# A change to a kernel

A Trainium2 kernel in Tile for eight cores. Each change is traced through the code before it is run; then its result is given, and at the end why.

## The inputs

From the reference program:

~~~python
D_MODEL = 2048
BATCH = 1
SEQ = 256
DEPTH = 1
D_MIX = D_MODEL
D_FOX = D_MIX // 2
D_HGRN = D_MIX - D_FOX
FOX_HEADS = 8
FOX_HEAD_DIM = D_FOX // FOX_HEADS
HGRN_EXPAND = 128
HGRN_HEADS = D_HGRN // HGRN_EXPAND
HGRN_DV = D_HGRN // HGRN_HEADS
D_FF = 5632
CONV_WIDTH = 3
PLE_DIM = 256
Q_BLOCK = 128
CHUNK = 64
EPS = 1e-6
OFF_FOX_K = D_FOX
OFF_FOX_V = 2 * D_FOX
OFF_FOX_F = 3 * D_FOX
OFF_HG_Q = OFF_FOX_F + FOX_HEADS
OFF_HG_F = OFF_HG_Q + D_HGRN
OFF_HG_I = OFF_HG_F + D_HGRN
OFF_HG_G = OFF_HG_I + D_HGRN
N_IN = OFF_HG_G + D_HGRN
kernel_name = 'fox_hgrn2_parallel_hybrid_block'
_drawn_inputs = setup_float32
def setup_float32(seed: int = 0) -> dict:
    key = jax.random.key(0)
    ks = jax.random.split(key, 20)
    f32 = jnp.float32
    def nrm(k, shape, fan_in):
        return jax.random.normal(k, shape, f32) * fan_in ** -0.5
    def gain(k, shape):
        return 1.0 + 0.01 * jax.random.normal(k, shape, f32)
    return {
        'x': jax.random.normal(ks[0], (BATCH, SEQ, D_MODEL), f32),
        'p': jax.random.normal(ks[1], (DEPTH, BATCH, SEQ, PLE_DIM), f32),
        'g_mix_pre': gain(ks[2], (DEPTH, D_MODEL)),
        'w_in': nrm(ks[3], (DEPTH, D_MODEL, N_IN), D_MODEL),
        'b_fox_f': jax.random.uniform(ks[4], (DEPTH, FOX_HEADS), f32, minval=1.0, maxval=4.0),
        'w_hgrn_lb': 0.1 * jax.random.normal(ks[5], (DEPTH, D_HGRN), f32),
        'g_hgrn_out': gain(ks[6], (DEPTH, HGRN_DV)),
        'w_out': nrm(ks[7], (DEPTH, D_MIX, D_MODEL), D_MIX),
        'g_mix_post': gain(ks[8], (DEPTH, D_MODEL)),
        'g_ffn_pre': gain(ks[9], (DEPTH, D_MODEL)),
        'w_up': nrm(ks[10], (DEPTH, D_MODEL, 2 * D_FF), D_MODEL),
        'conv_w': nrm(ks[11], (DEPTH, CONV_WIDTH, 2 * D_FF), CONV_WIDTH),
        'conv_b': 0.01 * jax.random.normal(ks[12], (DEPTH, 2 * D_FF), f32),
        'w_down': nrm(ks[13], (DEPTH, D_FF, D_MODEL), D_FF),
        'g_ffn_post': gain(ks[14], (DEPTH, D_MODEL)),
        'g_ple_in': gain(ks[15], (DEPTH, D_MODEL)),
        'w_ple_gate': nrm(ks[16], (DEPTH, D_MODEL, D_MODEL), D_MODEL),
        'w_ple_proj': nrm(ks[17], (DEPTH, PLE_DIM, D_MODEL), PLE_DIM),
        'g_ple_post': gain(ks[18], (DEPTH, D_MODEL)),
    }
def setup_float32(seed=0):
    import zlib
    import numpy as np
    out = dict(_drawn_inputs(seed))
    spreads = {}
    factors = {'g_mix_pre': 3.495,
     'g_hgrn_out': 34.377,
     'g_mix_post': 35.768,
     'g_ffn_pre': 40.4,
     'conv_b': 41.867,
     'g_ffn_post': 184.293,
     'g_ple_in': 175.018,
     'g_ple_post': 200.0}
    for name, (base, spread) in spreads.items():
        noise = np.random.default_rng([zlib.crc32(name.encode()), seed]).standard_normal(out[name].shape)
        drawn = base * np.exp(spread * noise) if base else spread * noise
        out[name] = __import__('jax').numpy.asarray(drawn.astype(out[name].dtype))
    for name, factor in factors.items():
        out[name] = (out[name] * factor).astype(out[name].dtype)
    return out
def setup_inputs():
    return {k: jnp.asarray(v).astype(jnp.bfloat16) for k, v in setup_float32(0).items()}
~~~

## The kernel

This version passes the check below. Parts that the changes do not touch are left out, as marked.

~~~python
import numpy as np
import concourse.bass as bass
from concourse import mybir
from concourse.libnrt import PhysicalAddress, get_dma_mask_from_physical, logical_to_physical_core_id
ACTF = mybir.ActivationFunctionType
ALU = mybir.AluOpType
AX = mybir.AxisListType
BF = mybir.dt.bfloat16
HF = mybir.dt.float16
F32 = mybir.dt.float32
EPS = 1e-6
D = 2048
G8 = [list(range(8))]
HS = (64, 32, 16, 8, 4, 2, 1)
def input_shard_spec():
    a = ("core_a", "core_b", "hbm")
    c = ("hbm", "core_a", "core_b")
    return {
        "x": (None, None, "hbm"),
        "w_in": (None, "hbm", None),
        "g_mix_pre": (None, "hbm"),
        "w_out": (None, None, c),
        "w_down": (None, a, None),
        "w_ple_gate": (None, None, c),
        "w_ple_proj": (None, None, c),
        "g_mix_post": (None, c),
        "g_ffn_pre": (None, c),
        "g_ffn_post": (None, c),
# ... lines 29 to 31 left out
def _constants():
    t = np.arange(128)
    s = t[:, None]
    cols = [s > t]
    for h in HS:
        mid = t - t % (2 * h) + h - 1
        lower = (t % (2 * h)) < h
        cols.append(np.where(lower, (s > t) & (s <= mid), (s > mid) & (s <= t)))
    cols.append(s <= t)
    s32, t32 = np.arange(128)[:, None] % 32, np.arange(32)[None, :]
    for h in HS[2:]:
        same = (s32 // (2 * h)) == (t32 // (2 * h))
        cols.append(same & (s32 % (2 * h) < h) & (t32 % (2 * h) >= h))
    cols.append(s32 == t32)
    cols.append(np.where(s < t, -1e30, 0.0))
    return np.concatenate(cols, axis=1).astype(mybir.dt.np(BF))
def kernel(tc, ins, outs):
    nc = tc.nc
    pid = nc.sync.partition_id()
    E = mybir.EngineType
    with (
        tc.sbuf_pool(name="sb", bufs=1) as sb,
        tc.sbuf_pool(name="wk", bufs=2) as wk,
        tc.psum_pool(name="ps", bufs=1) as pp,
        tc.manual_schedule(engines={E.PE, E.Activation, E.DVE, E.Pool, E.SP}),
    ):
        _body(tc, nc, ins, outs, pid, sb, wk, pp)
def _body(tc, nc, ins, outs, pid, sb, wk, pp):
    act, vec, pool, pe, sp = nc.scalar, nc.vector, nc.gpsimd, nc.tensor, nc.sync
    share = {"fs00": "Yh0", "fs01": "Yf0", "fs10": "Yh1", "fs11": "Yf1", "fr00": "w_k", "fr01": "w_hg",
             "fr10": "w_v", "fr11": "x", "HP0": "w_hf", "HP1": "w_hq", "OT0": "EK", "OT1": "EQ", "HG": "EB",  "w_mx": "hT",
             "w_g": "w_o", "aT0": "prod", "uc0": "cst", "cb0": "snd0", "cb1": "snd1", "cb2": "snd2",
             "mg_m0": "r_hf", "mg_m1": "r_hq", "h_m0": "gg", "h_m1": "ge", "mg_f0": "r_k", "mg_f1": "r_hg",
             "h_f0": "r_v", "h_f1": "r_if", "t_z0": "gs", "t_z1": "ro", "u_z0": "r_q", "u_z1": "rB", "z0": "zt", "z1": "ab",
             "t_q": "t_hq", "t_k": "t_hq", "t_hg": "t_hq"}
    def S(name, shape, dt=BF):
        return sb.tile(shape, dt, name=name, tag=share.get(name, name))
    def W(name, shape, dt=BF):
        return wk.tile(shape, dt, name=name)
    def P(bank, name, shape, dt=F32):
        return pp.tile(shape, dt, name=name, tag=f"b{bank}")
    def mm(out, lhsT, rhs, start, stop):
        return pe.matmul(out, lhsT, rhs, start=start, stop=stop, skip_group_check=True)
    def after(inst, other):
        tc.add_manual_dep(inst.ins, other.ins.name,
                          mybir.DependencyInfo(mybir.DependencyClass.Sync, mybir.DependencyReason.DATA),
                          reason="placed by hand")
# ... lines 79 to 81 left out
    def rsqrt(out, ssum, n):
        act.activation(out, ssum, ACTF.Ln, scale=1.0 / n, bias=epst[:])
        act.activation(out, out, ACTF.Exp, scale=-0.5)
    pair = pid // 2
    x = S("x", [128, 2, 1024])
    xsrc = ins["x"][0].rearrange("(a p) f -> p a f", p=128)
    for a in range(2):
        act.dma_start(out=x[:, a, :], in_=xsrc[:, a, :])
    act.preload_act_table_set("natural_log_exp_and_others")
    gv = S("gv", [13, 128])
    sp.dma_start(out=gv[0:8, :], in_=ins["g_mix_pre"][0].rearrange("(k f) -> k f", f=128))
    const = nc.inline_tensor(_constants(), name="mix_consts")
    cst = S("cst", list(const.shape))
    c_seg = cst[:, 0:1024]
    c_pre = cst[:, 1024:1152]
    c_msk = cst[:, 1152:1344]
    c_cau = cst[:, 1344:1472]
    win = ins["w_in"][0].rearrange("(kt p) n -> p kt n", p=128)
    def load_in(name, off, gate=None, n=256):
        t = S(name, [128, 8, n])
        d = sp.dma_start(out=t[:, :, 0:256], in_=win[:, :, bass.ds(pair * 256 + off, 256)])
        if gate is not None:
            after(d, gate)
        return t
    w_hf = load_in("w_hf", 4104)
    w_hq = load_in("w_hq", 3080)
    mine = {e: e.partition_id() % 2 for e in (act, vec)}
    other = {e: (e.partition_id() + 1) % 2 for e in (act, vec)}
    ident = S("ident", [128, 128])
    pool.memset(ident[:], 1.0)
    pool.affine_select(ident[:], ident[:], pattern=[[1, 128]], base=0, channel_multiplier=-1,
                       compare_op=ALU.is_equal, fill=0.0)
    identf = S("identf", [128, 128], F32)
    pool.tensor_copy(identf[:], ident[:])
    identh = S("identh", [128, 128], HF)
    pool.tensor_copy(identh[:], ident[:])
    onec = S("onec", [128, 256])
    pool.memset(onec[:], 1.0)
    c_one = onec[:, 0:128]
    onef = S("onef", [128, 128], F32)
    pool.memset(onef[:], 1.0)
    def warm(bank, n):
        pw = P(bank, "pwarm", [128, 256])
        for _ in range(n):
            mm(pw[:], c_one, onec[:], True, True)
    AT = S("AT", [128, 2, 128], HF)
    pool.memset(AT[:], 0.0)
    Yh = [S(f"Yh{b}", [128, 8, 128], HF) for b in range(2)]
    Yf = [S(f"Yf{b}", [128, 8, 128], HF) for b in range(2)]
    STm = [S(f"STm{b}", [128, 8, 3], F32) for b in range(2)]
    H = [S(f"H{b}", [128, 8, 256], HF) for b in range(2)]
    fs = [[S(f"fs{b}{p}", [128, 8, 128]) for p in range(2)] for b in range(2)]
    def gather(cc, sem, dst, src):
        send(cc, sem, dst, src)()
    def send(cc, sem, dst, src):
        inc = cc.remote_dma_broadcast_einops(dst, src, remote_sem=sem, repeat="R p f -> S p R f")
        return lambda: cc.wait_inc(sem, inc, acquire=[dst])
    names = ("ss", "hf", "hq", "if", "q", "k", "hg", "v")
    width = {"ss": 2, "if": 258}
    recv = {n: S("r_" + n, [128, width.get(n, 256)], F32) for n in names}
    flat = [t[:] for t in Yh + Yf] + [STm[0][:], STm[1][:], H[0][:], H[1][:]] + [recv[n][:] for n in names]
    with tc.collective(replica_groups=G8, shared_outs=flat, sems=len(flat)) as cc:
        def sendbuf(n):
            w = width.get(n, 256)
            return sb.tile([128, w], F32, name="s_" + n, tag=f"snd{names.index(n) % 3}")
        def swap(n, src):
            sem = cc.sems[8 + names.index(n)]
            for arm in tc.SwitchCoreId([mybir.EngineType.Pool], n=128):
                dst = logical_to_physical_core_id(arm.logical ^ 1, arm.node_id_4, trn_type="TRN2")
                pa = PhysicalAddress.from_phys(dst)
                cc.remote_dma(recv[n][:], src[:], remote_sem=sem, pid=pa.pnc, routing_id=pa.rid,
                              dma_engine_mask=get_dma_mask_from_physical(arm.pa.phys, dst))
            cc.wait_inc(sem, 16, acquire=[recv[n][:]])
        ss = S("ss", [128, 2, 2], F32)
        s0 = S("s0", [128, 2], F32)
        rx = S("rx", [128, 2], F32)
        warm(5, 9)
        pg = P(6, "pg", [128, 8], BF)
        pe.transpose(pg[:], gv[0:8, :], ident[0:8, 0:8])
# ... lines 161 to 164 left out
        def evac(g):
            a, k0 = g // 2, 4 * (g % 2)
            o = hT_[:, k0 : k0 + 4, 128 * a : 128 * a + 128]
            if g != 1:
                vec.tensor_tensor(o, ptx[g][:], gT[:, k0 : k0 + 4].unsqueeze(2).to_broadcast([128, 4, 128]), ALU.mult)
            else:
                for k in range(4):
                    act.activation(o[:, k, :], ptx[g][:, k, :], ACTF.Copy, scale=gT[:, k0 + k : k0 + k + 1])
        for a in range(2):
            for kt in range(8):
                pe.transpose(ptx[2 * a + kt // 4][:, kt % 4, :], x[:, a, 128 * kt : 128 * kt + 128], ident[:])
        def square(a):
            ja = S(f"ja{a}", [128, 512])
            jv = S(f"jv{a}", [128, 512])
            act.activation(ja[:], x[:, a, 0:512], ACTF.Square, accum_out=ss[:, a, 0:1])
            return vec.scalar_tensor_tensor(jv[:], x[:, a, 512:1024], 1.0, x[:, a, 512:1024], ALU.mult, ALU.mult,
                                            accum_out=ss[:, a, 1:2])
# ... lines 182 to 192 left out
        def tokmajor(bank, name, w, hook=None):
            ps = P(bank, name, [128, 2, 256])
            for b in range(2):
                if b and hook:
                    hook()
                for kt in range(8):
                    m = mm(ps[:, b, :], hT[kt][:, 128 * b : 128 * b + 128], w[:, kt, 0:256], b == 0 and kt == 0, kt == 7)
            return ps, m
        def featmajor(bank, name, w):
            ps = P(bank, name, [128, 2, 256])
            for h in range(2):
                for kt in range(8):
                    m = mm(ps[:, h, :], w[:, kt, 128 * h : 128 * h + 128], hT[kt], h == 0 and kt == 0, kt == 7)
            return ps, m
        def tok(ps, e, which, b=None):
            c = bass.ds(which[e] * 128, 128)
            return ps[:, :, c] if b is None else ps[:, b, c]
        def send_feat(n, ps):
            o = sendbuf(n)
            act.copy(o[:].unsqueeze(1), ps[:, bass.ds(other[act], 1), :])
            swap(n, o)
        def sum_feat(n, ps):
            t = S(f"t_{n}", [128, 256], F32)
            vec.tensor_tensor(t[:].unsqueeze(1), ps[:, bass.ds(mine[vec], 1), :], recv[n][:].unsqueeze(1), ALU.add)
            return t
        pz, m_hf = tokmajor(4, "pz_hf", w_hf)
        d = sp.dma_start(out=w_if[:, :, 256:258], in_=win[:, :, bass.ds(pair * 2 + 3072, 2)])
        after(d, m_hf)
        for i, n in enumerate(("g_ffn_pre", "g_ple_in")):
            d = sp.dma_start(out=gv[8 + 2 * i : 10 + 2 * i, :], in_=ins[n][0].rearrange("(k f) -> k f", f=128))
            after(d, m_hf)
        d = sp.dma_start(out=gv[12:13, :], in_=ins["g_hgrn_out"][0:1, :])
        after(d, m_hf)
        bfox = S("bfox", [128, 1])
        d = sp.dma_start(out=bfox[:], in_=ins["b_fox_f"][0:1, bass.ds(pid, 1)].to_broadcast([128, 1]))
        after(d, m_hf)
        d = sp.dma_start(out=cst[:], in_=const[:, :])
# ... lines 230 to 261 left out
        for b in range(2):
            for kt in range(8):
                m_if = mm(pf[:, b, :], hT[kt][:, 128 * b : 128 * b + 128], w_if[:, kt, 256:258], b == 0 and kt == 0, kt == 7)
        w_k = load_in("w_k", 1024, m_if)
        s_if = sendbuf("if")
        vec.scalar_tensor_tensor(lf[:], zt[:], 0.0, ab[:], ALU.min, ALU.subtract)
        vec.tensor_tensor(zm[:], zm[:], ab[:], ALU.subtract)
        zf = S("zf", [128, 2, 1], F32)
        vec.tensor_copy(s_if[:, 256:258].unsqueeze(2), pf[:, :, bass.ds(other[vec], 1)])
        vec.tensor_copy(zf[:], pf[:, :, bass.ds(mine[vec], 1)])
        act.activation(kk[:], zm[:], ACTF.Exp)
        qT = S("qT", [128, 2, 128], HF)
# ... lines 274 to 279 left out
        EB = S("EB", [128, 2, 8, 128], HF)
# ... lines 281 to 297 left out
        EK = S("EK", [128, 2, 8, 128], HF)
        EQ = S("EQ", [128, 2, 8, 128], HF)
        def products(e, b, c, which=(0, 1)):
            for dst, src, skip in [((EK, kT, 1), (EQ, qT, 0))[i] for i in which]:
                l0 = 1 if c == 0 and b == skip else 4 * c
                l1 = 4 * c + 4
                e.tensor_tensor(dst[:, b, l0:l1, :], EB[:, b, l0:l1, :],
                                src[:, b, :].unsqueeze(1).to_broadcast([128, l1 - l0, 128]), ALU.mult)
        ps_hg, m_hg = featmajor(4, "ps_hg", w_hg)
        send_feat("hg", ps_hg)
        products(vec, 0, 0)
        products(vec, 0, 1)
        fa = S("fa", [128, 2], F32)
        lff = S("lff", [128, 2], HF)
        zf_ = zf[:, :, 0]
        bfx = S("bfx", [128, 1], F32)
        vec.tensor_copy(bfx[:], bfox[:])
        vec.tensor_tensor(zf_, zf_, recv["if"][:, 256:258], ALU.add)
        for b in range(2):
            vec.tensor_scalar(zf[:, b, :], zf[:, b, :], rx[:, b : b + 1], bfx[:], ALU.mult, ALU.add)
        act.activation(fa[:], zf_, ACTF.Abs)
        act.activation(fa[:], fa[:], ACTF.Exp, scale=-1.0)
        act.activation(fa[:], fa[:], ACTF.Ln, bias=1.0)
        products(vec, 1, 0)
        products(vec, 1, 1)
        ps_k, m_k = featmajor(7, "ps_k", w_k)
        w_o = S("w_o", [128, 16, 256])
        osrc = ins["w_out"][0].rearrange("(kt p) n -> p kt n", p=128)
        def load_o(gate, q):
            d = sp.dma_start(out=w_o[:, 8 * q : 8 * q + 8, :], in_=osrc[:, 8 * q : 8 * q + 8, :])
            after(d, gate)
        load_o(m_hg, 0)
        load_o(m_k, 1)
        send_feat("k", ps_k)
        t_q = sum_feat("q", ps_q)
        fq = S("fq", [128, 256], HF)
        vec.scalar_tensor_tensor(fq[:], t_q[:], float(128 ** -0.5), rB[:], ALU.mult, ALU.mult)
        vec.tensor_scalar(zf_, zf_, 0.0, -1.0, ALU.min, ALU.mult)
        vec.tensor_tensor(lff[:], zf_, fa[:], ALU.add)
        iv = S("iv", [128, 2, 128], HF)
        r_i = recv["if"][:, 0:256].rearrange("p (b c) -> p b c", b=2)
        for b in range(2):
            vec.scalar_tensor_tensor(iv[:, b], tok(pz_if, vec, mine, b), rx[:, b : b + 1], r_i[:, b], ALU.mult, ALU.add)
        t_hg = sum_feat("hg", ps_hg)
        gg = S("gg", [128, 256], F32)
        ge = S("ge", [128, 256], F32)
        vec.tensor_tensor(gg[:], t_hg[:], rB[:], ALU.mult)
        fk = S("fk", [128, 256], HF)
        pAd = P(1, "pAd", [128, 2, 6, 32])
        for b in range(2):
            for g in range(4):
                sl = slice(32 * g, 32 * g + 32)
                mm(pAd[sl, b, 5, :], kT[:, b, sl], qT[:, b, sl], True, True)
                for l in range(5):
                    mm(pAd[sl, b, l, :], EK[:, b, 3 + l, sl], EQ[:, b, 3 + l, sl], True, True)
        pA = P(0, "pA", [128, 3, 128])
        for b in range(2):
            mm(pA[0:64, 1 + b, 64:128], EK[:, b, 1, 0:64], EQ[:, b, 1, 64:128], True, True)
            mm(pA[0:32, 1 + b, 32:64], EK[:, b, 2, 0:32], EQ[:, b, 2, 32:64], True, True)
            mm(pA[64:96, 1 + b, 96:128], EK[:, b, 2, 64:96], EQ[:, b, 2, 96:128], True, True)
# ... lines 358 to 369 left out
        act.copy(A01[:], pA[:, 0, :])
        act.activation(ge[:], gg[:], ACTF.Abs)
        act.activation(ge[:], ge[:], ACTF.Exp, scale=-1.0)
        act.activation(ge[:], ge[:], ACTF.Ln, bias=1.0)
# ... lines 374 to 382 left out
        sm = S("sm", [128, 2], F32)
        Pr = S("Pr", [128, 384], HF)
        rng = (slice(0, 128), slice(128, 384))
        pO = P(0, "pO", [128, 2, 128])
        pg2 = P(6, "pg2", [128, 13], BF)
        def hook():
            mm(pS[:, 0:128], fq[:, 0:128], fk[:, 0:128], False, True)
            mm(pS[:, 128:384], fq[:, 128:256], fk[:], False, True)
        pz_v, m_v = tokmajor(2, "pz_v", w_v, hook)
        for b in range(2):
            vec.tensor_reduce(nmx[:, b : b + 1], pS[:, rng[b]], AX.X, ALU.max, negate=True)
        for g in range(4):
            sl = slice(32 * g, 32 * g + 32)
            vec.tensor_copy(AT[sl, :, 32 * g : 32 * g + 32], red[sl, :, :])
        s_v = sendbuf("v")
        r_v = recv["v"][:].rearrange("p (b c) -> p b c", b=2)
        for b in range(2):
            act.activation(Pr[:, rng[b]], pS[:, rng[b]], ACTF.Exp, bias=nmx[:, b : b + 1], accum_out=sm[:, b : b + 1])
            if b == 0:
                act.copy(s_v[:].rearrange("p (b c) -> p b c", b=2), tok(pz_v, act, other))
        swap("v", s_v)
        mm(pO[:, 0, :], iv[:, 0, :], AT[:, 0, :], True, True)
        mm(pO[:, 1, :], iv[:, 0, :], A01[:], False, False)
        mm(pO[:, 1, :], iv[:, 1, :], AT[:, 1, :], False, True)
        pe.transpose(pg2[:], gv[:], ident[0:13, 0:13])
        vec.scalar_tensor_tensor(ge[:], gg[:], 0.0, ge[:], ALU.min, ALU.subtract)
        osq = S("osq", [128, 256])
        pO_ = pO[:].rearrange("p b t -> p (b t)")
        act.activation(osq[:], pO_, ACTF.Square)
        pR = P(1, "pR", [128, 256])
        mm(pR[:], c_one, osq[:], True, True)
        ro = S("ro", [128, 256], F32)
        act.activation(ro[:], pR[:], ACTF.Ln, scale=1.0 / 128, bias=epst[:])
        gT2 = S("gT2", [128, 5], F32)
        vec.tensor_copy(gT2[:], pg2[:, 8:13])
        gs = S("gs", [128, 256], F32)
        vec.scalar_tensor_tensor(gs[:], gg[:], gT2[:, 4:5], pO_, ALU.mult, ALU.mult)
        vec.reciprocal(sm[:], sm[:])
        for b in range(2):
            vec.tensor_scalar(Pr[:, rng[b]], Pr[:, rng[b]], sm[:, b : b + 1], None, ALU.mult)
        pPT = P(5, "pPT", [128, 3, 128], HF)
        for j in range(3):
            pe.transpose(pPT[:, j, :], Pr[:, 128 * j : 128 * j + 128], identh[:])
        vs = S("vs", [128, 2, 128], F32)
        vv = S("vv", [128, 2, 128], HF)
        vec.tensor_tensor(vs[:], tok(pz_v, vec, mine), r_v, ALU.add)
        PT = S("PT", [128, 3, 128], HF)
        vec.tensor_copy(PT[:], pPT[:])
        vec.scalar_tensor_tensor(ro[:], ro[:], -0.5, ge[:], ALU.mult, ALU.add)
        for b in range(2):
            vec.tensor_scalar(vv[:, b], vs[:, b], rx[:, b : b + 1], None, ALU.mult)
        act.activation(ro[:], ro[:], ACTF.Exp)
        warm(3, 8)
        pY = P(6, "pY", [128, 2, 128])
        mm(pY[:, 0, :], vv[:, 0, :], PT[:, 0, :], True, True)
        mm(pY[:, 1, :], vv[:, 0, :], PT[:, 1, :], False, False)
        mm(pY[:, 1, :], vv[:, 1, :], PT[:, 2, :], False, True)
        yhg = S("yhg", [128, 256], HF)
        yfx = S("yfx", [128, 256], HF)
        y_hg = vec.tensor_tensor(yhg[:], gs[:], ro[:], ALU.mult)
        y_done = act.copy(yfx[:], pY[:].rearrange("p b t -> p (b t)"))
        for b in range(2):
            gather(cc, cc.sems[b], Yh[b][:], yhg[:, 128 * b : 128 * b + 128])
            gather(cc, cc.sems[2 + b], Yf[b][:], yfx[:, 128 * b : 128 * b + 128])
        warm(3, 14)
        def load(gate, out, in_):
            d = sp.dma_start(out=out, in_=in_)
            after(d, gate)
        w_u = S("w_u", [128, 16, 2, 704])
        usrc = ins["w_up"][0].rearrange("(kt p) n -> p kt n", p=128)
        def load_u(gate, q0, q1):
            for q in range(q0, q1):
                k = 2 * (q // 2)
                load(gate, w_u[:, k : k + 2, q % 2, :], usrc[:, k : k + 2, bass.ds(pid * 704 + 5632 * (q % 2), 704)])
        xo = S("xo", [128, 2, 256])
        gp = {n: S(n, [128, 256]) for n in ("g_mix_post", "g_ffn_post", "g_ple_post")}
        load(m_hg, xo[:], xsrc[:, :, bass.ds(pair * 256, 256)])
        load(m_hg, gp["g_mix_post"][:], ins["g_mix_post"][0:1, :].to_broadcast([128, 256]))
        load_u(m_k, 0, 1)
        load_u(m_v, 1, 3)
        load_u(y_done, 3, 5)
        cwr = S("cwr", [8, 704])
        pt = S("pt", [128, 2, 256])
        w_pr = S("w_pr", [128, 2, 256])
        def load_small(gate):
            for half in range(2):
                cols = bass.ds(pid * 704 + 5632 * half, 704)
                load(gate, cwr[3 * half : 3 * half + 3, :], ins["conv_w"][0][:, cols])
                load(gate, cwr[6 + half : 7 + half, :], ins["conv_b"][0:1, cols])
            load(gate, pt[:], ins["p"][0, 0].rearrange("(a p) f -> p a f", p=128))
            load(gate, w_pr[:], ins["w_ple_proj"][0].rearrange("(k p) n -> p k n", p=128))
        def stats(b, name, src, gpost, res):
            st = S(f"st_{name}{b}", [128, 3], F32)
            mg = S(f"mg_{name}{b}", [128, 256], F32)
            j1, j2, j3 = (W(f"j{i}", [128, 256]) for i in range(3))
            vec.tensor_tensor(mg[:], src, gpost, ALU.mult)
            act.activation(j1[:], src, ACTF.Square, accum_out=st[:, 0:1])
            vec.scalar_tensor_tensor(j2[:], mg[:], 2.0, res, ALU.mult, ALU.mult, accum_out=st[:, 1:2])
            m = act.activation(j3[:], mg[:], ACTF.Square, accum_out=st[:, 2:3])
            return st, mg, m
        def post_rstd(b, name, ST):
            rd = S(f"rd_{name}{b}", [128, 3], F32)
            r = S(f"r_{name}{b}", [128, 2], F32)
            vec.tensor_reduce(rd[:], ST[:].rearrange("p r f -> p f r"), AX.X, ALU.add)
            rsqrt(r[:, 0:1], rd[:, 0:1], D)
            return rd, r
        def pre_rstd(b, name, rd, r, ssq):
            q = S(f"q_{name}{b}", [128, 1], F32)
            vec.scalar_tensor_tensor(q[:], rd[:, 2:3], r[:, 0:1], rd[:, 1:2], ALU.mult, ALU.add)
            vec.scalar_tensor_tensor(q[:], q[:], r[:, 0:1], ssq, ALU.mult, ALU.add)
            rsqrt(r[:, 1:2], q[:], D)
            return q
        def residual(b, name, mg, r, res, dt=F32):
            h = S(f"h_{name}{b}", [128, 256], dt)
            vec.scalar_tensor_tensor(h[:], mg[:], r[:, 0:1], res, ALU.mult, ALU.add)
            return h
        def featurize(b, name, t, gpre, bank, dt, idn):
            pT = P(bank, f"pT_{name}{b}", [128, 2, 128], dt)
            o = S(f"o_{name}{b}", [128, 2, 128], dt)
            for m in range(2):
                pe.transpose(pT[:, m, :], t[:, 128 * m : 128 * m + 128], idn[:])
            d = vec.tensor_tensor(o[:], pT[:], gpre.unsqueeze(2).to_broadcast([128, 2, 128]), ALU.mult)
            return o, d, pT
        def project(b):
            pM = P(5 + b, f"pM{b}", [128, 256])
            for half, Y in ((1, Yh[b]), (0, Yf[b])):
                for k in range(8):
                    mm(pM[:], Y[:, k, :], w_o[:, 8 * half + k, :],
                       half == 1 and k == 0, half == 0 and k == 7)
            return pM
        def mix_norm(b, pT):
            o = S(f"o_m{b}", [128, 2, 128], HF)
            d = vec.tensor_tensor(o[:], pT[:], gT2[:, 0:2].unsqueeze(2).to_broadcast([128, 2, 128]), ALU.mult)
            return o, d
        def turn(b, bank, hn):
            pT = P(bank, f"pT_m{b}", [128, 2, 128], HF)
            for m in range(2):
                pe.transpose(pT[:, m, :], hn[:, 128 * m : 128 * m + 128], identh[:])
            return pT
        w_mx = S("w_mx", [128, 16, 128])
        ubank = ((0, 1, 2), (3, 4, 7))
        NS = (4, 4, 3)
        pU = [None, None]
        def up_banks(b):
            pU[b] = [P(ubank[b][i], f"pU{b}{i}", [128, 4, 128]) for i in range(3)]
        def up_mm(b, slot, kt):
            w = w_mx[:, kt, :] if slot == 10 else w_u[:, kt, slot % 2, 128 * (slot // 2) : 128 * (slot // 2) + 128]
            mm(pU[b][slot // 4][:, slot % 4, :], w, H[b][:, slot_of[kt // 2], 128 * (kt % 2) : 128 * (kt % 2) + 128],
               kt == 0 and slot % 4 == 0, kt == 15)
        def up(b, KO, k0=0):
            for kt in range(k0, KO):
                for slot in range(10):
                    up_mm(b, slot, kt)
            for i in range(3):
                for kt in range(KO, 16):
                    for slot in range(4 * i, min(4 * i + 4, 10)):
                        up_mm(b, slot, kt)
            for kt in range(16):
                up_mm(b, 10, kt)
        sq1 = S("sq1", [128, 1], F32)
        og = S("og", [128, 2, 128], HF)
        h1, q1 = [None] * 2, [None] * 2
        hn = [S(f"hn{b}", [128, 256], HF) for b in range(2)]
        pM0 = project(0)
        st0 = S("st_m0", [128, 3], F32)
        mg0 = S("mg_m0", [128, 256], F32)
        g0 = vec.tensor_tensor(mg0[:], pM0[:], gp["g_mix_post"][:], ALU.mult)
        load_small(g0)
        j1, j2, j3 = (W(f"j{i}", [128, 256]) for i in range(3))
        act.activation(j1[:], pM0[:], ACTF.Square, accum_out=st0[:, 0:1])
        vec.scalar_tensor_tensor(j2[:], mg0[:], 2.0, xo[:, 0, :], ALU.mult, ALU.mult, accum_out=st0[:, 1:2])
        m0 = act.activation(j3[:], mg0[:], ACTF.Square, accum_out=st0[:, 2:3])
        gather(cc, cc.sems[4], STm[0][:], st0[:])
        load_u(m0, 5, 7)
        pM1 = project(1)
        st1 = S("st_m1", [128, 3], F32)
        mg1 = S("mg_m1", [128, 256], F32)
        j1, j2, j3 = (W(f"j{i}", [128, 256]) for i in range(3))
        rd0, r0 = post_rstd(0, "m", STm[0])
        vec.tensor_tensor(mg1[:], pM1[:], gp["g_mix_post"][:], ALU.mult)
        act.activation(j1[:], pM1[:], ACTF.Square, accum_out=st1[:, 0:1])
        q1[0] = pre_rstd(0, "m", rd0, r0, s0[:, 0:1])
        h1[0] = residual(0, "m", mg0, r0, xo[:, 0, :])
        vec.scalar_tensor_tensor(j2[:], mg1[:], 2.0, xo[:, 1, :], ALU.mult, ALU.mult, accum_out=st1[:, 1:2])
        act.activation(j3[:], mg1[:], ACTF.Square, accum_out=st1[:, 2:3])
        vec.tensor_scalar(hn[0][:], h1[0][:], r0[:, 1:2], None, ALU.mult)
        wait_st1 = send(cc, cc.sems[5], STm[1][:], st1[:])
        warm(1, 8)
        pTm0 = turn(0, 5, hn[0])
        o, d0 = mix_norm(0, pTm0)
        wait_h0 = send(cc, cc.sems[6], H[0][:], o[:].rearrange("p m t -> p (m t)"))
        wait_st1()
        wait_h0()
        load_u(d0, 7, 16)
        pcw = P(3, "pcw", [128, 6, 8], BF)
        for j in range(5):
            pe.transpose(pcw[:, j, :], cwr[:, 128 * j : 128 * j + 128], ident[0:8, 0:8])
        pe.transpose(pcw[0:64, 5, :], cwr[:, 640:704], ident[0:8, 0:8])
        pe.transpose(pcw[64:128, 5, :], cwr[:, 640:704], ident[0:8, 0:8])
        ppT = P(4, "ppT", [128, 2, 256], BF)
        for k in range(2):
            for a in range(2):
                pe.transpose(ppT[:, k, 128 * a : 128 * a + 128], pt[:, a, 128 * k : 128 * k + 128], ident[:])
        pT = S("pT", [128, 2, 256])
        vec.tensor_copy(pT[:], ppT[:])
        pE = P(7, "pE", [128, 2, 256])
        for b in range(2):
            for k in range(2):
                mm(pE[:, b, :], pT[:, k, 128 * b : 128 * b + 128], w_pr[:, k, :], b == 0 and k == 0, b == 1 and k == 1)
        warm(1, 8)
        up_banks(0)
        for kt in range(4):
            for slot in range(10):
                up_mm(0, slot, kt)
        rd1, r1 = post_rstd(1, "m", STm[1])
        q1[1] = pre_rstd(1, "m", rd1, r1, s0[:, 1:2])
        h1[1] = residual(1, "m", mg1, r1, xo[:, 1, :])
        vec.tensor_scalar(hn[1][:], h1[1][:], r1[:, 1:2], None, ALU.mult)
        pTm1 = turn(1, 6, hn[1])
        o, d1 = mix_norm(1, pTm1)
        gather(cc, cc.sems[7], H[1][:], o[:].rearrange("p m t -> p (m t)"))
        act.activation(sq1[:], q1[1][:], ACTF.Ln, scale=1.0 / D, bias=epst[:])
        act.activation(sq1[:], sq1[:], ACTF.Exp, scale=0.5)
        vec.tensor_tensor(og[:], pTm1[:], gT2[:, 2:4].unsqueeze(2).to_broadcast([128, 2, 128]), ALU.mult)
        cw = S("cw", [128, 11, 4], F32)
        cwp = cw[:, 0:10, :].rearrange("p (j two) f -> p two j f", two=2)
        for half in range(2):
            vec.tensor_copy(cwp[:, half, :, 0:3], pcw[:, 0:5, 3 * half : 3 * half + 3])
            vec.tensor_copy(cwp[:, half, :, 3:4], pcw[:, 0:5, 6 + half : 7 + half])
            sl = slice(64 * half, 64 * half + 64)
            vec.tensor_copy(cw[sl, 10, 0:3], pcw[sl, 5, 3 * half : 3 * half + 3])
            vec.tensor_copy(cw[sl, 10, 3:4], pcw[sl, 5, 6 + half : 7 + half])
        cwh = S("cwh", [128, 11, 1], HF)
        vec.tensor_copy(cwh[:], cw[:, :, 1:2])
        eh = S("eh", [128, 2, 256], F32)
        act.copy(eh[:], pE[:])
        w_d = S("w_d", [128, 6, D])
        dsrc = ins["w_down"][0]
        for j in range(6):
            n = 64 if j == 5 else 128
            load(d1, w_d[0:n, j, :], dsrc[128 * j : 128 * j + n, :])
        w_g = S("w_g", [128, 16, 256])
        gsrc = ins["w_ple_gate"][0].rearrange("(kt p) n -> p kt n", p=128)
        for q in range(2):
            load(d1, w_g[:, 8 * q : 8 * q + 8, :], gsrc[:, 8 * q : 8 * q + 8, :])
        for n in ("g_ffn_post", "g_ple_post"):
            load(d1, gp[n][:], ins[n][0:1, :].to_broadcast([128, 256]))
        for q in range(8):
            for half in range(2):
                pool.tensor_copy(w_mx[:, 2 * q : 2 * q + 2, 64 * half : 64 * half + 64],
                                 w_u[:, 2 * q : 2 * q + 2, half, 640:704])
    fr = [[S(f"fr{b}{p}", [128, 8, 128]) for p in range(2)] for b in range(2)]
    STf = [S(f"STf{b}", [128, 8, 3], F32) for b in range(2)]
    HP = [S(f"HP{b}", [128, 8, 256]) for b in range(2)]
    STz = [S(f"STz{b}", [128, 8, 1], F32) for b in range(2)]
    OT = [S(f"OT{b}", [128, 8, 256]) for b in range(2)]
    HG = S("HG", [128, 8, 256], HF)
    flat = [t[:] for u in (fr[0], fr[1], STf, HP, STz, OT, [HG]) for t in u]
    with tc.collective(replica_groups=G8, shared_outs=flat, sems=13) as cc:
# ... lines 642 to 646 left out
        def conv_head(b, i, then=None):
            n = NS[i]
            lo = 4 * i
            uc = S(f"uc{(3 * b + i) % 2}", [128, 4, 128], HF)
            cb = S(f"cb{i}", [128, 4, 128], HF)
            c1 = S("c1", [128, 4, 128], HF)
            c0 = S("c0", [128, 4, 128], HF)
            cbs[b, i] = cb
            act.copy(uc[:, 0:n, :], pU[b][i][:, 0:n, :])
            if then:
                then()
            if b == 0:
                pool.tensor_copy(hal[:, lo : lo + n, :], uc[:, 0:n, 126:128])
            for s in range(n):
                w = cw[:, lo + s, :]
                if s % 2 or b == 0:
                    act.activation(cb[:, s, :], uc[:, s, :], ACTF.Identity, scale=w[:, 2:3], bias=w[:, 3:4])
                else:
                    vec.tensor_scalar(cb[:, s, :], uc[:, s, :], w[:, 2:3], w[:, 3:4], ALU.mult, ALU.add)
                if s % 2:
                    act.activation(c0[:, s, :], uc[:, s, :], ACTF.Copy, scale=w[:, 0:1])
                else:
                    vec.tensor_scalar(c0[:, s, :], uc[:, s, :], w[:, 0:1], None, ALU.mult)
            vec.tensor_tensor(c1[:, 0:n, :], uc[:, 0:n, :], cwh[:, lo : lo + n, :].to_broadcast([128, n, 128]), ALU.mult)
            vec.tensor_tensor(cb[:, 0:n, 1:128], cb[:, 0:n, 1:128], c1[:, 0:n, 0:127], ALU.add)
            vec.tensor_tensor(cb[:, 0:n, 2:128], cb[:, 0:n, 2:128], c0[:, 0:n, 0:126], ALU.add)
            if b == 1:
                vec.tensor_tensor(cb[:, 0:n, 0:2], cb[:, 0:n, 0:2], hc[:, lo : lo + n, :], ALU.add)
        def conv_tail(b, i):
            cb = cbs[b, i]
            sg = W("sg", [128, 2, 128], HF)
            act.activation(sg[:], cb[:, 0 : 3 : 2, :], ACTF.Silu)
            if i == 2:
                um = W("um", [64, 128], HF)
                vec.tensor_copy(um[:], cb[64:128, 2, :])
                vec.tensor_tensor(aT[b][:, 4, :], sg[:, 0, :], cb[:, 1, :], ALU.mult)
                vec.tensor_tensor(aT[b][0:64, 5, :], sg[0:64, 1, :], um[:], ALU.mult)
            else:
                vec.tensor_tensor(aT[b][:, 2 * i : 2 * i + 2, :], sg[:], cb[:, 1:4:2, :], ALU.mult)
        up(0, 14, 4)
        up_banks(1)
        act.preload_act_table_set("silu_and_others")
        conv_head(0, 0)
        conv_head(0, 1)
        conv_tail(0, 0)
        conv_head(0, 2)
        conv_tail(0, 1)
        conv_tail(0, 2)
        pool.tensor_tensor(hc[:, :, 0], hal[:, :, 1], cw[:, :, 1], ALU.mult)
        pool.tensor_tensor(hm[:], hal[:, :, 0], cw[:, :, 0], ALU.mult)
        pool.tensor_tensor(hc[:, :, 0], hc[:, :, 0], hm[:], ALU.add)
        pool.tensor_tensor(hc[:, :, 1], hal[:, :, 1], cw[:, :, 0], ALU.mult)
        up(1, 0)
        dbank = ((0, 1, 2, 5), (3, 4, 7, 6))
        def down(b, c):
            pd = P(dbank[b][c], f"pd{b}{c}", [128, 8, 64])
            for j in range(6):
                np_ = 64 if j == 5 else 128
                mm(pd[:].rearrange("p r f -> p (r f)"), aT[b][0:np_, j, :],
                   w_d[0:np_, j, :].rearrange("p (r q f) -> p q r f", r=8, q=4)[:, c], j == 0, j == 5)
            return pd
        def evacuate(b, c, pd, e):
            c2 = 64 * (c % 2)
            (act.copy if e is act else vec.tensor_copy)(
                fs[b][c // 2][:, :, c2 : c2 + 64].rearrange("p (k h) f -> p h k f", h=2),
                pd[:].rearrange("p (h k) f -> p h k f", h=2))
            if c % 2:
                p = c // 2
                sem = cc.sems[2 * b + p]
                inc = cc.remote_dma_broadcast_einops(fr[b][p][:], fs[b][p][:], remote_sem=sem,
                                                     rearrange="R P S F -> S P R F")
                cc.wait_inc(sem, inc, acquire=[fr[b][p][:]])
        def reduced(b, pF=None, pieces=(0, 1)):
            pF = pF or P(dbank[b][0], f"pF{b}", [128, 256])
            for p in pieces:
                for r in range(8):
                    mm(pF[:, 128 * p : 128 * p + 128], ident[:], fr[b][p][:, r, :], p == 0 and r == 0, r == 7)
            return pF
        def ff_stats(b, pF):
            st, mg, _ = stats(b, "f", pF[:], gp["g_ffn_post"][:], h1[b][:])
            gather(cc, cc.sems[4 + b], STf[b][:], st[:])
            return mg
        def ple_rows(b, mg):
            rd, r = post_rstd(b, "f", STf[b])
            hb = residual(b, "fb", mg, r, h1[b][:], BF)
            pre_rstd(b, "f", rd, r, q1[b][:])
            return hb, r
        def ple_turn(b, hb):
            pT = P(dbank[b][1], f"pT_f{b}", [128, 2, 128], BF)
            for m in range(2):
                pe.transpose(pT[:, m, :], hb[:, 128 * m : 128 * m + 128], ident[:])
            return pT
        def ple_send(b, pT, mg, r):
            o = S(f"o_f{b}", [128, 2, 128], BF)
            vec.tensor_tensor(o[:], pT[:], gT2[:, 2:4].unsqueeze(2).to_broadcast([128, 2, 128]), ALU.mult)
            gather(cc, cc.sems[6 + b], HP[b][:], o[:].rearrange("p m t -> p (m t)"))
            return residual(b, "f", mg, r, h1[b][:])
        def ple_mm(pG, X, k0=0, k1=16):
            for kt in range(k0, k1):
                mm(pG[:], X[:, slot_of[kt // 2], 128 * (kt % 2) : 128 * (kt % 2) + 128], w_g[:, kt, :], kt == 0, kt == 15)
        def gated(b, t):
            z = S(f"z{b}", [128, 256], F32)
            jz = W("j0", [128, 256])
            st = S(f"st_z{b}", [128, 1], F32)
            vec.tensor_tensor(z[:], t[:], eh[:, b, :], ALU.mult)
            vec.scalar_tensor_tensor(jz[:], z[:], 1.0, z[:], ALU.mult, ALU.mult, accum_out=st[:])
            gather(cc, cc.sems[8 + b], STz[b][:], st[:])
            return z
        def gain(z):
            vec.tensor_tensor(z[:], z[:], gp["g_ple_post"][:], ALU.mult)
        def final_rstd(b):
            rd = S(f"rd_z{b}", [128, 1], F32)
            r = S(f"r_z{b}", [128, 1], F32)
            vec.tensor_reduce(rd[:], STz[b][:].rearrange("p r f -> p f r"), AX.X, ALU.add)
            rsqrt(r[:], rd[:], D)
            return r
        def finish(b, z, r, h2):
            ot = S(f"ot{b}", [128, 256])
            vec.scalar_tensor_tensor(ot[:], z[:], r, h2[:], ALU.mult, ALU.add)
            gather(cc, cc.sems[10 + b], OT[b][:], ot[:])
            for h in range(2):
                sp.dma_start(out=outs[0][0][128 * b : 128 * b + 128, 1024 * h : 1024 * h + 1024].rearrange("t (k f) -> t k f", k=4),
                             in_=OT[b][:, h : 8 : 2, :])
        gather(cc, cc.sems[12], HG[:], og[:].rearrange("p m t -> p (m t)"))
        conv_head(1, 0)
        conv_head(1, 1)
# ... lines 773 to 808 left out
        oB = S("o_f1", [128, 2, 128])
        vec.tensor_tensor(oB[:], pTB[:], gT2[:, 2:4].unsqueeze(2).to_broadcast([128, 2, 128]), ALU.mult)
        gather(cc, cc.sems[7], HP[1][:], oB[:].rearrange("p m t -> p (m t)"))
        tA = S("t_z0", [128, 256], F32)
        act.activation(tA[:], pGA[:], ACTF.Sigmoid, scale=rA[:, 1:2])
# ... lines 814 to 840 left out
~~~

## The check

Each version is built for the chip and then run in the instruction-level simulator with its race detector on. The run must end, and the outputs must be finite and agree with the reference within bounds. A version can fail by a data race, a semaphore race, a deadlock, NaN or inf, wrong values, a read of memory that it has not written, or a refusal by the build. The simulator fills memory that was never written with NaN and refuses most reads of bytes that still belong to an earlier tile. Tile gives a tile its slot at its first write; tiles of one tag take their slots in the order in which the code first writes them, while other ready work may be reordered; a deadlock over slots is found when the kernel is built.

## Change 1, to the kernel above

~~~diff
--- before.py
+++ after.py
@@ -105,6 +105,7 @@
         return t
     w_hf = load_in("w_hf", 4104)
     w_hq = load_in("w_hq", 3080)
+    pid_act = act.partition_id()
     mine = {e: e.partition_id() % 2 for e in (act, vec)}
     other = {e: (e.partition_id() + 1) % 2 for e in (act, vec)}
     ident = S("ident", [128, 128])
@@ -329,6 +330,15 @@
         load_o(m_hg, 0)
         load_o(m_k, 1)
         send_feat("k", ps_k)
+        cwr = S("cwr", [8, 704])
+        pt = S("pt", [128, 2, 256])
+        w_pr = S("w_pr", [128, 2, 256])
+        act.dma_start(out=pt[:], in_=ins["p"][0, 0].rearrange("(a p) f -> p a f", p=128))
+        act.dma_start(out=w_pr[:], in_=ins["w_ple_proj"][0].rearrange("(k p) n -> p k n", p=128))
+        for half in range(2):
+            cols = bass.ds(pid_act * 704 + 5632 * half, 704)
+            act.dma_start(out=cwr[3 * half : 3 * half + 3, :], in_=ins["conv_w"][0][:, cols])
+            act.dma_start(out=cwr[6 + half : 7 + half, :], in_=ins["conv_b"][0:1, cols])
         t_q = sum_feat("q", ps_q)
         fq = S("fq", [128, 256], HF)
         vec.scalar_tensor_tensor(fq[:], t_q[:], float(128 ** -0.5), rB[:], ALU.mult, ALU.mult)
@@ -415,11 +425,11 @@
         act.activation(ro[:], pR[:], ACTF.Ln, scale=1.0 / 128, bias=epst[:])
         gT2 = S("gT2", [128, 5], F32)
         vec.tensor_copy(gT2[:], pg2[:, 8:13])
+        vec.reciprocal(sm[:], sm[:])
+        for b in range(2):
+            vec.tensor_scalar(Pr[:, rng[b]], Pr[:, rng[b]], sm[:, b : b + 1], None, ALU.mult)
         gs = S("gs", [128, 256], F32)
         vec.scalar_tensor_tensor(gs[:], gg[:], gT2[:, 4:5], pO_, ALU.mult, ALU.mult)
-        vec.reciprocal(sm[:], sm[:])
-        for b in range(2):
-            vec.tensor_scalar(Pr[:, rng[b]], Pr[:, rng[b]], sm[:, b : b + 1], None, ALU.mult)
         pPT = P(5, "pPT", [128, 3, 128], HF)
         for j in range(3):
             pe.transpose(pPT[:, j, :], Pr[:, 128 * j : 128 * j + 128], identh[:])
@@ -458,19 +468,8 @@
         gp = {n: S(n, [128, 256]) for n in ("g_mix_post", "g_ffn_post", "g_ple_post")}
         load(m_hg, xo[:], xsrc[:, :, bass.ds(pair * 256, 256)])
         load(m_hg, gp["g_mix_post"][:], ins["g_mix_post"][0:1, :].to_broadcast([128, 256]))
-        load_u(m_k, 0, 1)
-        load_u(m_v, 1, 3)
-        load_u(y_done, 3, 5)
-        cwr = S("cwr", [8, 704])
-        pt = S("pt", [128, 2, 256])
-        w_pr = S("w_pr", [128, 2, 256])
-        def load_small(gate):
-            for half in range(2):
-                cols = bass.ds(pid * 704 + 5632 * half, 704)
-                load(gate, cwr[3 * half : 3 * half + 3, :], ins["conv_w"][0][:, cols])
-                load(gate, cwr[6 + half : 7 + half, :], ins["conv_b"][0:1, cols])
-            load(gate, pt[:], ins["p"][0, 0].rearrange("(a p) f -> p a f", p=128))
-            load(gate, w_pr[:], ins["w_ple_proj"][0].rearrange("(k p) n -> p k n", p=128))
+        load_u(m_v, 0, 2)
+        load_u(y_done, 2, 4)
         def stats(b, name, src, gpost, res):
             st = S(f"st_{name}{b}", [128, 3], F32)
             mg = S(f"mg_{name}{b}", [128, 256], F32)
@@ -529,12 +528,9 @@
             w = w_mx[:, kt, :] if slot == 10 else w_u[:, kt, slot % 2, 128 * (slot // 2) : 128 * (slot // 2) + 128]
             mm(pU[b][slot // 4][:, slot % 4, :], w, H[b][:, slot_of[kt // 2], 128 * (kt % 2) : 128 * (kt % 2) + 128],
                kt == 0 and slot % 4 == 0, kt == 15)
-        def up(b, KO, k0=0):
-            for kt in range(k0, KO):
-                for slot in range(10):
-                    up_mm(b, slot, kt)
+        def up_rest(b, k0):
             for i in range(3):
-                for kt in range(KO, 16):
+                for kt in range(k0, 16):
                     for slot in range(4 * i, min(4 * i + 4, 10)):
                         up_mm(b, slot, kt)
             for kt in range(16):
@@ -546,14 +542,13 @@
         pM0 = project(0)
         st0 = S("st_m0", [128, 3], F32)
         mg0 = S("mg_m0", [128, 256], F32)
-        g0 = vec.tensor_tensor(mg0[:], pM0[:], gp["g_mix_post"][:], ALU.mult)
-        load_small(g0)
+        vec.tensor_tensor(mg0[:], pM0[:], gp["g_mix_post"][:], ALU.mult)
         j1, j2, j3 = (W(f"j{i}", [128, 256]) for i in range(3))
         act.activation(j1[:], pM0[:], ACTF.Square, accum_out=st0[:, 0:1])
         vec.scalar_tensor_tensor(j2[:], mg0[:], 2.0, xo[:, 0, :], ALU.mult, ALU.mult, accum_out=st0[:, 1:2])
         m0 = act.activation(j3[:], mg0[:], ACTF.Square, accum_out=st0[:, 2:3])
         gather(cc, cc.sems[4], STm[0][:], st0[:])
-        load_u(m0, 5, 7)
+        load_u(m0, 4, 6)
         pM1 = project(1)
         st1 = S("st_m1", [128, 3], F32)
         mg1 = S("mg_m1", [128, 256], F32)
@@ -567,13 +562,6 @@
         act.activation(j3[:], mg1[:], ACTF.Square, accum_out=st1[:, 2:3])
         vec.tensor_scalar(hn[0][:], h1[0][:], r0[:, 1:2], None, ALU.mult)
         wait_st1 = send(cc, cc.sems[5], STm[1][:], st1[:])
-        warm(1, 8)
-        pTm0 = turn(0, 5, hn[0])
-        o, d0 = mix_norm(0, pTm0)
-        wait_h0 = send(cc, cc.sems[6], H[0][:], o[:].rearrange("p m t -> p (m t)"))
-        wait_st1()
-        wait_h0()
-        load_u(d0, 7, 16)
         pcw = P(3, "pcw", [128, 6, 8], BF)
         for j in range(5):
             pe.transpose(pcw[:, j, :], cwr[:, 128 * j : 128 * j + 128], ident[0:8, 0:8])
@@ -583,6 +571,14 @@
         for k in range(2):
             for a in range(2):
                 pe.transpose(ppT[:, k, 128 * a : 128 * a + 128], pt[:, a, 128 * k : 128 * k + 128], ident[:])
+        warm(1, 12)
+        pTm0 = turn(0, 5, hn[0])
+        o, d0 = mix_norm(0, pTm0)
+        wait_h0 = send(cc, cc.sems[6], H[0][:], o[:].rearrange("p m t -> p (m t)"))
+        wait_st1()
+        wait_h0()
+        load_u(d0, 6, 9)
+        warm(1, 6)
         pT = S("pT", [128, 2, 256])
         vec.tensor_copy(pT[:], ppT[:])
         pE = P(7, "pE", [128, 2, 256])
@@ -591,16 +587,21 @@
                 mm(pE[:, b, :], pT[:, k, 128 * b : 128 * b + 128], w_pr[:, k, :], b == 0 and k == 0, b == 1 and k == 1)
         warm(1, 8)
         up_banks(0)
-        for kt in range(4):
-            for slot in range(10):
-                up_mm(0, slot, kt)
+        def up_part(b, k0, k1):
+            for kt in range(k0, k1):
+                for slot in range(10):
+                    up_mm(b, slot, kt)
+        up_part(0, 0, 2)
         rd1, r1 = post_rstd(1, "m", STm[1])
         q1[1] = pre_rstd(1, "m", rd1, r1, s0[:, 1:2])
         h1[1] = residual(1, "m", mg1, r1, xo[:, 1, :])
         vec.tensor_scalar(hn[1][:], h1[1][:], r1[:, 1:2], None, ALU.mult)
         pTm1 = turn(1, 6, hn[1])
         o, d1 = mix_norm(1, pTm1)
-        gather(cc, cc.sems[7], H[1][:], o[:].rearrange("p m t -> p (m t)"))
+        wait_h1 = send(cc, cc.sems[7], H[1][:], o[:].rearrange("p m t -> p (m t)"))
+        wait_h1()
+        load_u(d1, 9, 16)
+        up_part(0, 2, 9)
         act.activation(sq1[:], q1[1][:], ACTF.Ln, scale=1.0 / D, bias=epst[:])
         act.activation(sq1[:], sq1[:], ACTF.Exp, scale=0.5)
         vec.tensor_tensor(og[:], pTm1[:], gT2[:, 2:4].unsqueeze(2).to_broadcast([128, 2, 128]), ALU.mult)
@@ -612,6 +613,8 @@
             sl = slice(64 * half, 64 * half + 64)
             vec.tensor_copy(cw[sl, 10, 0:3], pcw[sl, 5, 3 * half : 3 * half + 3])
             vec.tensor_copy(cw[sl, 10, 3:4], pcw[sl, 5, 6 + half : 7 + half])
+        up_banks(1)
+        up_part(1, 0, 6)
         cwh = S("cwh", [128, 11, 1], HF)
         vec.tensor_copy(cwh[:], cw[:, :, 1:2])
         eh = S("eh", [128, 2, 256], F32)
@@ -683,8 +686,10 @@
                 vec.tensor_tensor(aT[b][0:64, 5, :], sg[0:64, 1, :], um[:], ALU.mult)
             else:
                 vec.tensor_tensor(aT[b][:, 2 * i : 2 * i + 2, :], sg[:], cb[:, 1:4:2, :], ALU.mult)
-        up(0, 14, 4)
-        up_banks(1)
+        for kt in range(9, 13):
+            up_part(0, kt, kt + 1)
+            up_part(1, kt - 3, kt - 2)
+        up_rest(0, 13)
         act.preload_act_table_set("silu_and_others")
         conv_head(0, 0)
         conv_head(0, 1)
@@ -696,7 +701,7 @@
         pool.tensor_tensor(hm[:], hal[:, :, 0], cw[:, :, 0], ALU.mult)
         pool.tensor_tensor(hc[:, :, 0], hc[:, :, 0], hm[:], ALU.add)
         pool.tensor_tensor(hc[:, :, 1], hal[:, :, 1], cw[:, :, 0], ALU.mult)
-        up(1, 0)
+        up_rest(1, 10)
         dbank = ((0, 1, 2, 5), (3, 4, 7, 6))
         def down(b, c):
             pd = P(dbank[b][c], f"pd{b}{c}", [128, 8, 64])
~~~

### Trace

1. Hunks in order.
   - `pid_act = act.partition_id()` is added: a register value on the scalar engine.
   - `cwr`, `pt` and `w_pr` move from inside `load_small`, on the sync queue after `g0`, to six `act.dma_start` calls after `send_feat("k", ps_k)`.
   - The `reciprocal` of `sm` and the two `Pr` scalings move ahead of `gs`.
   - The `load_u` ranges are recut, the `m_k` gate drops out, and `load_small` and `g0` go.
   - `up` becomes `up_rest`, with a new `up_part`.
   - The `pcw` (bank 3) and `ppT` (bank 4) transposes move ahead of `turn(0, 5, hn[0])`; warm counts on bank 1 change.
   - `gather` of `H[1]` is split into `send` and an immediate `wait_h1()`.
   - `up_banks(1)` (banks 3, 4, 7) and `up_part(1, 0, 6)` move into the first collective, before `eh` is copied from `pE` (bank 7).
   - The second collective interleaves `up_part(0, kt, kt + 1)` with `up_part(1, kt - 3, kt - 2)`.

2. The small loads: are they legal and complete? The inputs are bfloat16 and so are the tiles, so nothing is cast. The Trainium skill's DMA page lists plain copies from the scalar queue as hardware-generated. The column offset runs from 0 to 7 * 704 + 5632 = 10560, plus 704 = 11264 = 2 * 5632: in bounds. `cwr` rows: half 0 writes 0..2 and 6, half 1 writes 3..5 and 7, so all eight rows. None of the three tags appears in `share`, so no earlier tile is overwritten. The first readers, the `pcw` and `ppT` transposes and the `pE` matmuls, come later in the code under the same names, and Tile makes them wait for the DMAs. SBUF sizes are unchanged.

3. The DVE move. `sm` is filled by `accum_out=sm[:, b : b + 1]` in the two Exp activations, which stand earlier. `Pr` is scaled before `pe.transpose(pPT[:, j, :], Pr...)` in both versions. `gs` still reads `gT2` after its copy, and `pO_` is its only PSUM tensor input. Its consumer `yhg` comes later, so only the timing differs.

4. Does `w_u` remain fully loaded? The ranges are 0–2, 2–4, 4–6, 6–9 and 9–16, sixteen pieces. Piece q fills kt = 2 * (q // 2) and the next, half q % 2. First trip: `up_part(0, 0, 2)` uses kt 0 and 1, pieces 0 and 1. Middle: `up_part(0, 2, 9)` reaches kt 8, pieces 8 and 9. Piece 9 is written by `load_u(d1, 9, 16)`, placed just before it. Last: kt 15 uses pieces 14 and 15. Every read follows its write in the code.

5. Could the `d1` gate close a circle? `d1` is the DVE result of `mix_norm(1, pTm1)`, which needs `turn(1, 6, hn[1])`. On PE that turn follows only `up_part(0, 0, 2)`, which needs pieces 0 and 1, gated by `m_v`. The sync queue before piece 9 holds gates `y_done`, `m0` and `d0`, all computed from earlier stages. The chain runs one way.

6. Loop counts for the up product. For b = 0: kt 0–1, 2–8, then 9, 10, 11, 12, then `up_rest(0, 13)` with 13–15. For b = 1: 0–5, then 6, 7, 8, 9, then `up_rest(1, 10)` with 10–15. Slots 0–9 therefore see each kt once, and slot 10 gets its sixteen in `up_rest`.
   - Start flags: `kt == 0 and slot % 4 == 0` fires at slots 0, 4 and 8, once per bank. Slots 1–3, 5–7 and 9 find their bits clear and overwrite at kt 0.
   - Slot 10 first writes in `up_rest`, with its columns' bits still clear. This is the clear-then-overwrite rule of the Trainium skill's PSUM page. Interleaving b = 0 and b = 1 uses disjoint banks (0, 1, 2) and (3, 4, 7).

7. `H[1]` is read earlier now. `up_part(1, 0, 6)` follows `wait_h1()`, which runs `cc.wait_inc(sem, inc, acquire=[dst])` with `dst` being `H[1][:]`. `H[0]` is read inside the same collective after `wait_h0()` in the same manner. Semaphores 4–7 keep one send and one wait each; `wait_st1()` and `wait_h0()` still precede the reads of `STm[1]` and `H[0]`.

8. Banks 3 and 4. `pU10` first writes bank 3 in `up_part(1, 0, 6)`. `pcw` is last read by the `cw` copies just above; Tile holds the slot until they finish. `ppT` is last read by `vec.tensor_copy(pT[:], ppT[:])`, long before. With `pcw` and `ppT` moved earlier, only banks 1 and 5 are used by the lines they jump over, so first-write order in b3 and b4 is unchanged. Their transposes need the step 2 loads, `ident` and older tiles in those banks.

9. Bank 7 is the sharp place: `act.copy(eh[:], pE[:])` comes after the code's first write of `pU12`. Does PE stall for ever at kt 0, slot 8? The slot needs `pE` released, so it needs the `eh` copy. That copy is on ACT, behind the Ln and Exp of `sq1`, which need `q1[1]`. DVE makes `q1[1]` from `rd1`, `r1` and `STm[1]`, before PE reaches this point. `pE`'s own matmuls are earlier on PE. None of the ACT predecessors needs a matmul from `up_part(1, ...)`. ACT thus copies `eh`, the slot frees, and PE continues. Because the release depends on all accessors of `pE`, the copy cannot see `pU12`'s data.

10. DVE around the same place: `cwh` after `up_part(1, 0, 6)` needs only `cw`. The `cw` copies that PE awaits follow `og` on DVE, which needs `pTm1`, finished earlier on PE. No wait goes back.

11. Second collective: `conv_head(0, i)` reads banks 0–2 while PE writes 3, 4 and 7, so no bank is shared. Slot 10 needs `w_mx`, copied by Pool at the end of the first collective from pieces loaded by then; `up_rest` stands after it. `conv_head(1, ...)` follows `up_rest(1, 10)`.

12. The names removed are `up`, `load_small` and `g0`; their printed uses are all replaced. Left-out lines, such as 773 to 808, are marked untouched and are not guessed at. The forecast is that this version passes. The riskiest new access is `pU12`'s first write in bank 7 ahead of the `eh` copy, closed by `act.copy(eh[:], pE[:])` on another engine, with inputs that do not wait for the stalled matmul.

Verdict before the run: it passes the check (chance of passing: 83 in 100).

### Result

The version passed the check.

## Why change 1 passed

A near version failed with a data race:

~~~text
concourse.bass_interp.WorkerRaceCondition: Worker process crashed during simulation: 1 (exit code 1), 2 (exit code 1), 3 (exit code 1), 4 (exit code 1), 6 (exit code 1), 7 (exit code 1)
Worker 1 raised bass_rust.RaceCondition: Multi-core race on H0_149: prior op issued by core 0, current op issued by core 0 (detected on core 0)
READ(H0_149) without proper synchronization with prior op WRITE(H0_149) that updates collective_6_88 to 2, but this READ only waited on collective_6_88 >= 0.
[cut]
~~~

From that version to this one:

~~~diff
--- before.py
+++ after.py
@@ -577,4 +577,5 @@
         wait_h0 = send(cc, cc.sems[6], H[0][:], o[:].rearrange("p m t -> p (m t)"))
         wait_st1()
+        wait_h0()
         load_u(d0, 6, 9)
         warm(1, 6)
@@ -599,5 +600,4 @@
         o, d1 = mix_norm(1, pTm1)
         wait_h1 = send(cc, cc.sems[7], H[1][:], o[:].rearrange("p m t -> p (m t)"))
-        wait_h0()
         wait_h1()
         load_u(d1, 9, 16)
~~~

It holds because each wait declaration stands before the reads that it must cover. The near version broke this at H[0]. `up_part(0, 0, 2)` runs `up_mm`, whose matmuls read `H[b][:, slot_of[kt // 2], ...]`, and `H[0]` is filled by all eight cores' pushes on `cc.sems[6]`.

`cc.wait_inc` executes nothing by default. It makes this core's later accesses of the `acquire` buffers wait for the count, which here is 16, since each sender adds 2. `wait_h0` is the closure that `send` returns, so the declaration takes effect where it is called.

The near version called `wait_h0()` only after `o, d1 = mix_norm(1, pTm1)`, below `up_part(0, 0, 2)`. Its message fits: a READ of `H0_149` "only waited on collective_6_88 >= 0", while a WRITE "updates collective_6_88 to 2". The reader is likely one of the `up_part(0, 0, 2)` matmuls; the message names no instruction.

This version calls `wait_h0()` straight after `wait_st1()`, above those matmuls, and no race is reported. `wait_h1()` likewise stands above `up_part(1, 0, 6)`, the first reader of `H[1]`.

On a chip. No chip run of this version is shown, and a pass in the simulator leaves that open.

The trace in hindsight. The forecast was right. Step 7 decided it: it places the reads of `H[0]` after `wait_h0()` and those of `H[1]` after `wait_h1()`. Step 12 ranks bank 7 as riskiest, but the near version broke at `H[0]`.

Step 5 is false in "On PE that turn follows only `up_part(0, 0, 2)`". The `pcw` and `ppT` transposes, `turn(0, 5, hn[0])`, the `pE` matmuls and the warm matmuls precede it too, and `up_part(0, 0, 2)` needs `H[0]` besides pieces 0 and 1. The chain still runs one way.

The pass settles for the checker the doubts of steps 5 and 9, a circular gate and a bank 7 stall. The definition of `slot_of` is left out, so which slices of `H` are read is not shown.

To carry over. When a wait is split from its send into a closure and matmuls are moved, check that the closure is called above the first read of the buffer in `acquire=`, because `cc.wait_inc` protects only later accesses.
